# A change to a kernel

A Trainium2 kernel in Tile for eight cores. Each change is traced through the code before it is run; then its result is given, and at the end why.

## The inputs

From the reference program:

~~~python
D_MODEL = 1024
BATCH = 1
SEQ = 512
DEPTH = 2
HEAD_DIM = 64
N_HEADS = D_MODEL // HEAD_DIM
A_KV_HEADS = 4
CMP_BLOCK = 32
CMP_STRIDE = 16
CMP_HIDDEN = 256
SEL_BLOCK = 64
N_SELECT = 16
WINDOW_A = 512
QUERY_BLOCK = 128
B_KV_HEADS = 2
WINDOW_B = 128
N_A_LAYERS = max(1, DEPTH // 2)
D_FF = 2816
CONV_WIDTH = 3
ROPE_THETA = 10000.0
EPS = 1e-6
NEG = -1e30
FORCE = 1e6
A_SPLIT = [N_HEADS * HEAD_DIM] + [A_KV_HEADS * HEAD_DIM] * 6 + [3 * N_HEADS]
A_IN_COLS = sum(A_SPLIT)
kernel_name = 'hybrid_nsa_swa_sink_yoco_convffn'
_drawn_inputs = setup_float32
def setup_float32(seed: int = 0) -> dict:
    key = jax.random.key(0)
    ks = jax.random.split(key, 18)
    d = D_MODEL
    n_a = N_A_LAYERS
    n_b = DEPTH - N_A_LAYERS
    f32 = jnp.float32
    def w(k, shape, fan_in):
        return jax.random.normal(k, shape, f32) * (fan_in ** -0.5)
    def gain(k, shape):
        return 1.0 + 0.02 * jax.random.normal(k, shape, f32)
    return {
        'x': jax.random.normal(ks[0], (BATCH, SEQ, d), f32),
        'norm_attn': gain(ks[1], (DEPTH, d)),
        'norm_ffn': gain(ks[2], (DEPTH, d)),
        'a_w_in': w(ks[3], (n_a, d, A_IN_COLS), d),
        'a_cmp_pos': 0.1 * jax.random.normal(ks[4], (n_a, 2, CMP_BLOCK, HEAD_DIM), f32),
        'a_cmp_w1': w(ks[5], (n_a, 2, CMP_BLOCK * HEAD_DIM, CMP_HIDDEN), CMP_BLOCK * HEAD_DIM),
        'a_cmp_w2': w(ks[6], (n_a, 2, CMP_HIDDEN, HEAD_DIM), CMP_HIDDEN),
        'a_w_out': w(ks[7], (n_a, d, d), d),
        'kv_norm': gain(ks[8], (d,)),
        'b_w_kv': w(ks[9], (d, 2 * B_KV_HEADS * HEAD_DIM), d),
        'b_w_q': w(ks[10], (n_b, d, d), d),
        'b_sinks': jax.random.normal(ks[11], (n_b, N_HEADS), f32),
        'b_w_out': w(ks[12], (n_b, d, d), d),
        'ffn_w_in': w(ks[13], (DEPTH, d, 2 * D_FF), d),
        'ffn_conv_w': w(ks[14], (DEPTH, CONV_WIDTH, 2 * D_FF), CONV_WIDTH),
        'ffn_conv_b': 0.02 * jax.random.normal(ks[15], (DEPTH, 2 * D_FF), f32),
        'ffn_w_out': w(ks[16], (DEPTH, D_FF, d), D_FF),
        'final_norm': gain(ks[17], (d,)),
    }
def setup_float32(seed=0):
    import zlib
    import numpy as np
    out = dict(_drawn_inputs(seed))
    spreads = {}
    factors = {'norm_attn': 7.632,
     'norm_ffn': 2.674,
     'kv_norm': 8.0,
     'b_sinks': 31.344,
     'ffn_conv_b': 2.68,
     'final_norm': 8.248}
    for name, (base, spread) in spreads.items():
        noise = np.random.default_rng([zlib.crc32(name.encode()), seed]).standard_normal(out[name].shape)
        drawn = base * np.exp(spread * noise) if base else spread * noise
        out[name] = jnp.asarray(drawn.astype(out[name].dtype))
    for name, factor in factors.items():
        out[name] = (out[name] * factor).astype(out[name].dtype)
    return out
def setup_inputs():
    return {k: jnp.asarray(v).astype(jnp.bfloat16) for k, v in setup_float32(0).items()}
~~~

## The kernel

This version passes the check below.

~~~python
from contextlib import ExitStack
import numpy as np
import ml_dtypes
import concourse.bass as bass
from concourse import mybir
dt = mybir.dt
ALU = mybir.AluOpType
AF = mybir.ActivationFunctionType
AX = mybir.AxisListType
BF, F16, F32 = dt.bfloat16, dt.float16, dt.float32
P = 128
T = 4
NCH = 2
CT = T // NCH
TK = CT * 16
CW = CT * 128
G8 = [list(range(8))]
NEG = -1e30
EPS = 1e-6
MT = [(0, 128), (128, 128), (256, 96)]
def input_shard_spec():
    return {}
def _tables():
    half = 32
    inv = np.float32(10000.0) ** (-np.arange(half, dtype=np.float32) / np.float32(half))
    ang = np.arange(512, dtype=np.float32)[:, None] * inv[None, :]
    cos = np.cos(ang).astype(np.float32).reshape(4, 128, 32).transpose(1, 0, 2)
    sin = np.sin(ang).astype(np.float32).reshape(4, 128, 32).transpose(1, 0, 2)
    sins = np.concatenate([-sin, sin], axis=2)
    cang = (np.arange(32, dtype=np.float32) * 16 + 31)[:, None] * inv[None, :]
    ccos = np.zeros((128, 32), np.float32)
    csin = np.zeros((128, 64), np.float32)
    ccos[:32] = 0.5 * np.cos(cang)
    csin[:32, :32] = -0.5 * np.sin(cang)
    csin[:32, 32:] = 0.5 * np.sin(cang)
    row = (np.arange(128) >= 31).astype(np.float32)[:, None]
    ident = np.eye(128, dtype=np.float32)
    c32 = np.concatenate(
        [cos.reshape(128, 128), sins.reshape(128, 256), ccos, csin, row, ident], axis=1
    )
    q = np.arange(128)[:, None]
    k = np.arange(128)[None, :]
    prev = np.where(k > q, 0.0, NEG)
    cur = np.where(k <= q, 0.0, NEG)
    cm = np.zeros((128, 4, 32))
    for t in range(4):
        e = np.arange(32)[None, :] * 16 + 31
        cm[:, t, :] = np.where(e <= t * 128 + q, 0.0, NEG)
    bfm = np.concatenate([ident, prev, cur, cm.reshape(128, 128)], axis=1).astype(ml_dtypes.bfloat16)
    sel = (np.arange(128)[:, None] % 16 == np.arange(16)[None, :]).astype(np.float16)
    f16m = np.concatenate([ident.astype(np.float16), sel], axis=1)
    c16 = np.concatenate([bfm, f16m.view(ml_dtypes.bfloat16)], axis=1)
    return np.ascontiguousarray(c32), np.ascontiguousarray(c16)
def kernel(tc, ins, outs):
    nc = tc.nc
    V, S, PE, PO, SY = nc.vector, nc.scalar, nc.tensor, nc.gpsimd, nc.sync
    dbg = ins.get("_dbg", {})
    pid = SY.partition_id()
    grp = pid // 2
    grpB = pid // 4
    c32, c16 = _tables()
    c32d = nc.inline_tensor(c32, name="c32")
    c16d = nc.inline_tensor(c16, name="c16")
    with tc.sbuf_pool(name="w", bufs=1) as wp, tc.sbuf_pool(name="a", bufs=1) as ap_, \
            tc.sbuf_pool(name="r", bufs=3) as rp, \
            tc.psum_pool(name="mm", bufs=3) as pmm, tc.psum_pool(name="ps", bufs=3) as pss, \
            tc.psum_pool(name="po", bufs=2) as poo, ExitStack() as es_:
        early = ExitStack()
        ep = early.enter_context(tc.sbuf_pool(name="e", bufs=1))
        def et(shape, d, name):
            return ep.tile(shape, d, name=name)
        def wt(shape, d, name):
            return wp.tile(shape, d, name=name)
        def mm(shape, d=F32, name="mm"):
            return pmm.tile(shape, d, name="mmt", tag="mm")
        def ds(a, n):
            return bass.ds(a, n)
        xs = [et([P, 1024], BF, f"x{t}") for t in range(T)]
        x2 = ins["x"][0]
        wA = et([P, 8, 518], BF, "wA")
        wv3 = ins["a_w_in"][0].rearrange("(k p) c -> p k c", p=P)
        k16 = wt([P, c16.shape[1]], BF, "k16")
        gn = wt([48, P], BF, "gn")
        def ld_wa(i):
            base = [1536, 2048, 1024, 1280, 1792, 2304][i]
            SY.dma_start(out=wA[:, :, 128 + 64 * i:192 + 64 * i], in_=wv3[:, :, ds(grp * 64 + base, 64)])
        wmt = wt([P, 512], BF, "wmt")
        PO.memset(wmt[:], 0.0)
        S.dma_start(out=k16[:], in_=c16d[:, :])
        SY.dma_start(out=wA[:, :, 0:128], in_=wv3[:, :, ds(pid * 128, 128)])
        S.dma_start(out=gn[0:16, :], in_=ins["norm_attn"][:, :].rearrange("l (k p) -> (l k) p", p=P))
        ld_wa(0)
        S.dma_start(out=gn[16:32, :], in_=ins["norm_ffn"][:, :].rearrange("l (k p) -> (l k) p", p=P))
        ld_wa(1)
        S.dma_start(out=gn[32:40, :], in_=ins["kv_norm"][:].rearrange("(k p) -> k p", p=P))
        S.dma_start(out=gn[40:48, :], in_=ins["final_norm"][:].rearrange("(k p) -> k p", p=P))
        for t in range(T):
            SY.dma_start(out=xs[t][:], in_=x2[t * P:(t + 1) * P, :])
        k32 = wt([P, c32.shape[1]], F32, "k32")
        SY.dma_start(out=k32[:], in_=c32d[:, :])
        for i in range(2, 6):
            ld_wa(i)
        SY.dma_start(out=wA[:, :, 512:518], in_=wv3[:, :, ds(pid * 6 + 2560, 6)])
        w1 = et([P, 32, 256], BF, "w1")
        for a in range(2):
            SY.dma_start(out=w1[64 * a:64 * a + 64, :, :],
                         in_=ins["a_cmp_w1"][0, a].rearrange("(i d) h -> d i h", d=64))
        posn = wt([32, 2, 64], BF, "posn")
        SY.dma_start(out=posn[:], in_=ins["a_cmp_pos"][0].rearrange("a i d -> i a d"))
        w2 = wt([P, 2, 2, 64], BF, "w2")
        for a in range(2):
            SY.dma_start(out=w2[:, a, :, :], in_=ins["a_cmp_w2"][0, a].rearrange("(h p) d -> p h d", p=P))
        xo = [wt([TK, 1024], BF, f"xo{c}") for c in range(NCH)]
        for t in range(T):
            SY.dma_start(out=xo[t // CT][16 * (t % CT):16 * (t % CT) + 16, :], in_=x2[ds(pid * 16 + t * P, 16), :])
        wo = [wt([P, 8, 1024], BF, "wo0"), None]
        SY.dma_start(out=wo[0][:], in_=ins["a_w_out"][0].rearrange("(k p) c -> p k c", p=P))
        fin = [wt([P, 8, 704], BF, "fin0"), None]
        fout = [wt([P, 3, 1024], BF, "fout0"), None]
        cvn = wt([8, 704], BF, "cvn")
        def load_ffn(l):
            v = ins["ffn_w_in"][l].rearrange("(k p) c -> p k c", p=P)
            for s in range(2):
                SY.dma_start(out=fin[l][:, :, 352 * s:352 * s + 352], in_=v[:, :, ds(pid * 352 + 2816 * s, 352)])
            o = ins["ffn_w_out"][l]
            SY.dma_start(out=fout[l][:, 0:2, :], in_=o[ds(pid * 352, 256), :].rearrange("(k p) c -> p k c", p=P))
            SY.dma_start(out=fout[l][0:96, 2, :], in_=o[ds(pid * 352 + 256, 96), :])
        for l in range(2):
            for s in range(2):
                SY.dma_start(out=cvn[4 * l:4 * l + 3, 352 * s:352 * s + 352],
                             in_=ins["ffn_conv_w"][l][:, ds(pid * 352 + 2816 * s, 352)])
                SY.dma_start(out=cvn[4 * l + 3:4 * l + 4, 352 * s:352 * s + 352],
                             in_=ins["ffn_conv_b"][l:l + 1, ds(pid * 352 + 2816 * s, 352)])
        load_ffn(0)
        wB = wt([P, 8, 256], BF, "wB")
        SY.dma_start(out=wB[:, :, 0:128], in_=ins["b_w_q"][0].rearrange("(k p) c -> p k c", p=P)[:, :, ds(pid * 128, 128)])
        bkv = ins["b_w_kv"][:, :].rearrange("(k p) c -> p k c", p=P)
        for s in range(2):
            SY.dma_start(out=wB[:, :, 128 + 64 * s:192 + 64 * s], in_=bkv[:, :, ds(grpB * 64 + 128 * s, 64)])
        snk = wt([P, 2], BF, "snk")
        SY.dma_start(out=snk[:], in_=ins["b_sinks"][0, ds(pid * 2, 2)].partition_broadcast(P))
        identb = k16[:, 0:128]
        mprev = k16[:, 128:256]
        mcur = k16[:, 256:384]
        mband = k16[:, 128:384]
        def cmask(t):
            return k16[:, 384 + 32 * t:384 + 32 * t + 31]
        ident16 = k16[:, 512:640].bitcast(F16)
        sel = k16[:, 640:656].bitcast(F16)
        cos = k32[:, 0:128].rearrange("p (t d) -> p t d", t=4)
        sins = k32[:, 128:384].rearrange("p (t d) -> p t d", t=4)
        ccos = k32[:, 384:416]
        csin = k32[:, 416:480]
        rowv = k32[:, 480:481]
        identf = k32[:, 481:609]
        ones = wt([P, P], BF, "ones")
        V.memset(ones[:], 1.0 / 1024.0)
        gT = wt([P, 48], F32, "gT")
        pg = mm([P, 48], BF)
        PE.transpose(pg[:], gn[:], identb[0:48, 0:48])
        S.copy(gT[:], pg[:])
        cv = wt([P, 6, 8], F32, "cv")
        def conv_params():
            for s in range(2):
                for m, (o, n) in enumerate(MT):
                    pc = mm([P, 8], BF)
                    PE.transpose(pc[0:n, :], cvn[0:8, 352 * s + o:352 * s + o + n], identb[0:8, 0:8])
                    if s == 0:
                        S.copy(cv[0:n, m, :], pc[0:n, :])
                    else:
                        S.mul(cv[0:n, 3 + m, :], pc[0:n, :], 0.5)
        def g_ap(i, w):
            return gT[:, 8 * i:8 * i + 8].unsqueeze(2).to_broadcast([P, 8, w])
        def rsqrt(out, x, n):
            y = rp.tile([P, n], F32, name="rsy", tag=f"rsy{n}", bufs=2)
            a = rp.tile([P, n], F32, name="rsa", tag=f"rsa{n}", bufs=2)
            yi = y[:].bitcast(dt.int32)
            V.tensor_scalar(out=yi, in0=x.bitcast(dt.int32), scalar1=1, scalar2=None, op0=ALU.arith_shift_right)
            V.tensor_scalar(out=yi, in0=yi, scalar1=-1.0, scalar2=1597463007.0, op0=ALU.mult, op1=ALU.add)
            for i in range(2):
                V.tensor_tensor(out=a[:], in0=y[:], in1=y[:], op=ALU.mult)
                V.scalar_tensor_tensor(out=a[:], in0=a[:], scalar=-0.5, in1=x, op0=ALU.mult, op1=ALU.mult)
                V.scalar_tensor_tensor(out=out if i else y[:], in0=a[:], scalar=1.5, in1=y[:], op0=ALU.add, op1=ALU.mult)
        xT = [et([P, 8, P], BF, f"xT{t}") for t in range(T)]
        ssq = wt([P, T], F32, "ssq")
        rstd = wt([P, T], F32, "rstd")
        hrstd = wt([P, T], F32, "hrstd")
        junk = ep.tile([P, 1024], BF, name="junk", tag="junk", bufs=1)
        msq = wt([P, T], F32, "msq")
        whi = et([P, 8, 256], F16, "whi")
        wlo = et([P, 8, 256], F16, "wlo")
        wvv = et([P, 8, 262], F16, "wvv")
        for k in range(8):
            g = gT[:, k:k + 1]
            S.mul(whi[:, k, :], wA[:, k, 0:256], g)
            V.scalar_tensor_tensor(out=wlo[:, k, :], in0=wA[:, k, 0:256], scalar=g, in1=whi[:, k, :],
                                   op0=ALU.mult, op1=ALU.subtract)
        def x_t(t):
            pt = mm([P, 8, P], BF)
            for k in range(8):
                PE.transpose(pt[:, k, :], xs[t][:, k * P:(k + 1) * P], identb)
            V.tensor_copy(xT[t][:], pt[:])
            S.activation(junk[:], xs[t][:], AF.Square, accum_out=ssq[:, t:t + 1])
        for t in range(T):
            x_t(t)
        V.tensor_scalar(out=msq[:], in0=ssq[:], scalar1=1.0 / 1024.0, scalar2=EPS, op0=ALU.mult, op1=ALU.add)
        rsqrt(rstd[:], msq[:], T)
        V.tensor_scalar(out=hrstd[:], in0=rstd[:], scalar1=0.5, scalar2=None, op0=ALU.mult)
        for k in range(8):
            if k < 4:
                PO.tensor_scalar(out=wvv[:, k, :], in0=wA[:, k, 256:518], scalar1=gT[:, k:k + 1], scalar2=None, op0=ALU.mult)
            else:
                S.mul(wvv[:, k, :], wA[:, k, 256:518], gT[:, k:k + 1])
        cosr = et([P, T, 32], F32, "cosr")
        sinr = et([P, T, 64], F32, "sinr")
        qA = [wt([P, 2, P], F16, f"qA{t}") for t in range(T)]
        kT = wt([P, 4, 512], F16, "kT")
        vsb = [wt([P, 256], F16, f"vsb{t}") for t in range(T)]
        gates = [wt([P, 6], F32, f"gates{t}") for t in range(T)]
        kv = wt([P, 544], F16, "kv")
        pas = [None] * T
        def proj_qk(ts):
            for t in ts:
                pas[t] = pss.tile([P, 4, 2, 32], F32, name="pas", tag="s")
            for k in range(8):
                for w in (whi, wlo):
                    for t in ts:
                        PE.matmul(pas[t][:], xT[t][:, k, :], w[:, k, :], start=k == 0 and w is whi, stop=k == 7 and w is wlo)
        def rope_a(t):
            V.tensor_scalar(out=cosr[:, t, :], in0=cos[:, t, :], scalar1=rstd[:, t:t + 1], scalar2=None, op0=ALU.mult)
            V.tensor_scalar(out=sinr[:, t, :], in0=sins[:, t, :], scalar1=rstd[:, t:t + 1], scalar2=None, op0=ALU.mult)
            pa = pas[t]
            t1 = rp.tile([P, 4, 2, 32], F32, name="t1", tag="t1", bufs=2)
            t2 = rp.tile([P, 4, 2, 32], F32, name="t2", tag="t2", bufs=2)
            cb = cosr[:, t, :].unsqueeze(1).unsqueeze(1).to_broadcast([P, 4, 2, 32])
            V.tensor_tensor(out=t1[:], in0=pa[:], in1=cb, op=ALU.mult)
            for hf in range(2):
                V.tensor_tensor(out=t2[:, :, hf, :], in0=pa[:, :, 1 - hf, :],
                                in1=sinr[:, t, 32 * hf:32 * hf + 32].unsqueeze(1).to_broadcast([P, 4, 32]), op=ALU.mult)
            sm = ep.tile([P, 4, 64], F32, name="sm", tag="sm", bufs=2)
            V.tensor_tensor(out=sm[:], in0=t1[:].rearrange("p h s d -> p h (s d)"),
                            in1=t2[:].rearrange("p h s d -> p h (s d)"), op=ALU.add)
            qk = ep.tile([P, 12, 64], F16, name="qk", tag="qk", bufs=2)
            ksb = sm[:, 2:4, :].unsqueeze(2).to_broadcast([P, 2, 2, 64])
            khi = qk[:, 4:8, :].rearrange("p (b u) d -> p b u d", u=2)
            klo = qk[:, 8:12, :].rearrange("p (b u) d -> p b u d", u=2)
            S.copy(qk[:, 0:4:2, :], sm[:, 0:2, :])
            S.copy(khi, ksb)
            PO.tensor_tensor(out=qk[:, 1:4:2, :], in0=sm[:, 0:2, :], in1=qk[:, 0:4:2, :], op=ALU.subtract)
            for u in range(2):
                PO.tensor_tensor(out=klo[:, :, u, :], in0=sm[:, 2:4, :], in1=khi[:, :, u, :], op=ALU.subtract)
            pq = mm([P, 6, P], F16)
            for i in range(6):
                PE.transpose(pq[:, i, :], qk[:, 2 * i:2 * i + 2, :].rearrange("p a d -> p (a d)"), ident16)
            S.mul(qA[t][:], pq[:, 0:2, :], 0.125)
            V.tensor_copy(kT[:, :, t * P:(t + 1) * P], pq[:, 2:6, :])
        def proj_v(t):
            pv = mm([P, 262])
            for k in range(8):
                PE.matmul(pv[:], xT[t][:, k, :], wvv[:, k, :], start=k == 0, stop=k == 7)
            S.mul(vsb[t][:, 0:128], pv[:, 0:128], rstd[:, t:t + 1])
            S.mul(vsb[t][:, 128:256], pv[:, 128:256], rstd[:, t:t + 1])
            th = rp.tile([P, 6], F32, name="gth", tag="gth")
            S.activation(th[:], pv[:, 256:262], AF.Tanh, scale=hrstd[:, t:t + 1])
            V.tensor_scalar(out=gates[t][:], in0=th[:], scalar1=0.5, scalar2=0.5, op0=ALU.mult, op1=ALU.add)
            if t == 0:
                V.tensor_scalar(out=gates[t][:, 0:6:3], in0=gates[t][:, 0:6:3], scalar1=rowv, scalar2=None, op0=ALU.mult)
            pk = mm([P, P], F16)
            PE.transpose(pk[:], vsb[t][:, 0:128], ident16)
            V.tensor_copy(kv[:, t * P:(t + 1) * P], pk[:])
        proj_qk((0, 1))
        rope_a(0)
        rope_a(1)
        proj_qk((2, 3))
        for t in range(T):
            proj_v(t)
        rope_a(2)
        rope_a(3)
        hb = wt([P, 4], F32, "hb")
        z = wt([P, 4, 31], F32, "z")
        zz = wt([P, 4, 31], F32, "zz")
        hid = wt([P, 4, 31], F16, "hid")
        vcc = wt([31, 64], F16, "vcc")
        c1 = wt([31, 2, 32], F32, "c1")
        c2 = wt([31, 2, 32], F32, "c2")
        kcd = wt([31, 64], F32, "kcd")
        kcx = wt([31, 4, 64], F16, "kcx")
        kccT = wt([P, 2, 31], F16, "kccT")
        def compress():
            ppos = mm([P, 32], BF)
            PE.transpose(ppos[:], posn[:].rearrange("i a d -> i (a d)"), identb[0:32, 0:32])
            V.tensor_copy(kv[:, 512:544], ppos[:])
            phids = [mm([P, 2, 33]) for _ in range(2)]
            for hf in range(2):
                for i in range(32):
                    for a in range(2):
                        o = 64 * a
                        PE.matmul(phids[a][:, hf, :], w1[o:o + 64, i, hf * P:hf * P + P],
                                  kv[o:o + 64, i:i + 16 * 32 + 1:16], start=i == 0, stop=i == 31)
            for a in range(2):
                V.tensor_copy(hb[:, 2 * a:2 * a + 2], phids[a][:, :, 32])
                V.tensor_tensor(out=z[:, 2 * a:2 * a + 2, :], in0=phids[a][:, :, 0:31],
                                in1=hb[:, 2 * a:2 * a + 2].unsqueeze(2).to_broadcast([P, 2, 31]), op=ALU.add)
            V.tensor_tensor(out=zz[:], in0=z[:], in1=z[:], op=ALU.mult)
            V.tensor_scalar(out=zz[:], in0=zz[:], scalar1=0.044715, scalar2=1.0, op0=ALU.mult, op1=ALU.add)
            V.tensor_tensor(out=zz[:], in0=zz[:], in1=z[:], op=ALU.mult)
            S.activation(zz[:], zz[:], AF.Tanh, scale=0.7978845608028654)
            V.scalar_tensor_tensor(out=hid[:], in0=zz[:], scalar=1.0, in1=z[:], op0=ALU.add, op1=ALU.mult)
            pkc = mm([P, 2, 2, 32])
            for a in range(2):
                for hf in range(2):
                    PE.matmul(pkc[0:31, a, :, :], hid[:, 2 * a + hf, :], w2[:, a, hf, :], start=hf == 0, stop=hf == 1)
            S.mul(vcc[:], pkc[0:31, 1, :, :].rearrange("p s d -> p (s d)"), 0.5)
            V.tensor_tensor(out=c1[:], in0=pkc[0:31, 0, :, :], in1=ccos[0:31, :].unsqueeze(1).to_broadcast([31, 2, 32]), op=ALU.mult)
            for hf in range(2):
                V.tensor_tensor(out=c2[:, hf, :], in0=pkc[0:31, 0, 1 - hf, :], in1=csin[0:31, 32 * hf:32 * hf + 32], op=ALU.mult)
            V.tensor_tensor(out=kcd[:], in0=c1[:].rearrange("p s d -> p (s d)"), in1=c2[:].rearrange("p s d -> p (s d)"), op=ALU.add)
            kcb = kcd[:].unsqueeze(1).to_broadcast([31, 2, 64])
            V.tensor_copy(kcx[:, 0:2, :], kcb)
            V.tensor_tensor(out=kcx[:, 2:4, :], in0=kcb, in1=kcx[:, 0:2, :], op=ALU.subtract)
            pkt = mm([P, 2, 32], F16)
            for i in range(2):
                PE.transpose(pkt[:, i, 0:31], kcx[:, 2 * i:2 * i + 2, :].rearrange("p a d -> p (a d)"), ident16[0:31, 0:31])
            V.tensor_copy(kccT[:], pkt[:, :, 0:31])
            conv_params()
        gB = wt([P, 8, 256], F16, "gB")
        snf = wt([P, 2], F32, "snf")
        nsnk = wt([P, 2], F32, "nsnk")
        def scale_b():
            for k in range(8):
                PO.tensor_scalar(out=gB[:, k, 0:128], in0=wB[:, k, 0:128], scalar1=gT[:, 8 + k:9 + k], scalar2=None, op0=ALU.mult)
                PO.tensor_scalar(out=gB[:, k, 128:256], in0=wB[:, k, 128:256], scalar1=gT[:, 32 + k:33 + k], scalar2=None, op0=ALU.mult)
            PO.tensor_copy(snf[:], snk[:])
            PO.tensor_scalar(out=nsnk[:], in0=snk[:], scalar1=-1.0, scalar2=None, op0=ALU.mult)
        flip = [0]
        def evac(out, in_):
            flip[0] ^= 1
            if flip[0]:
                V.tensor_copy(out, in_)
            else:
                S.copy(out, in_)
        def pv_unit(po, units, vs):
            n = len(units)
            kn = units[0][2]
            pe_ = mm([P, 512], F16)
            for i, (E, o, kn) in enumerate(units):
                PE.transpose(pe_[0:kn, i * P:i * P + P], E[:, o:o + kn], ident16)
            es = rp.tile([P, 512], F16, name="es", tag="es", bufs=3)
            evac(es[0:kn, 0:n * P], pe_[0:kn, 0:n * P])
            for i, (dst, v, st, sp) in enumerate(vs):
                PE.matmul(dst, es[0:kn, i * P:i * P + P], v, start=st, stop=sp)
        osb = [[wt([P, 8, CT, 16], F16, f"osb{l}{c}") for c in range(NCH)] for l in range(2)]
        A = {}
        def scores_a(t):
            nk = (t + 1) * P
            den = rp.tile([P, 2, 3], F32, name="den", tag="den", bufs=4)
            nm = rp.tile([P, 2, 3], F32, name="nm", tag="nm", bufs=4)
            po = poo.tile([P, 2, 3, 64], F32, name="po", tag="po")
            A[t] = (den, nm, po, {})
            per = max(1, 512 // nk)
            units = [(h, br) for br in (1, 2) for h in range(2)]
            for g in range(0, 4, per):
                ps = pss.tile([P, 512], F32, name="psS", tag="s")
                us = units[g:g + per]
                for i, (h, br) in enumerate(us):
                    pp = ps[:, i * nk:(i + 1) * nk]
                    PE.matmul(pp, qA[t][:, h, :], kT[:, br - 1, 0:nk], start=True, stop=False)
                    PE.matmul(pp, qA[t][:, h, :], kT[:, br + 1, 0:nk], start=False, stop=False)
                    PE.matmul(ps[:, (i + 1) * nk - P:(i + 1) * nk], identb, mcur, start=False, stop=True)
                nmu = rp.tile([P, 4], F32, name="nmu", tag="nmu", bufs=6)
                V.tensor_reduce(out=nmu[:, 0:len(us)], in_=ps[:, 0:len(us) * nk].rearrange("p (u k) -> p u k", k=nk),
                                axis=AX.X, op=ALU.max, negate=True)
                for i, (h, br) in enumerate(us):
                    E = rp.tile([P, 512], F16, name="E", tag="E", bufs=8)
                    S.activation(E[:, 0:nk], ps[:, i * nk:(i + 1) * nk], AF.Exp, bias=nmu[:, i:i + 1], accum_out=den[:, h, br:br + 1])
                    A[t][3][h, br] = E
        def pv_a(t):
            den, nm, po, Es = A[t]
            for br in (1, 2):
                for h in range(2):
                    E = Es[h, br]
                    pv_unit(po, [(E, b * P, P) for b in range(t + 1)],
                            [(po[:, h, br, :], vsb[b][:, 64 * (br + 1):64 * (br + 2)], b == 0, b == t) for b in range(t + 1)])
        def cmp_a(t):
            den, nm, po, Es = A[t]
            ps = pss.tile([P, 2, 31], F32, name="psC", tag="s")
            for h in range(2):
                PE.matmul(ps[:, h, :], qA[t][:, h, :], kccT[:, 0, :], start=True, stop=False)
                PE.matmul(ps[:, h, :], qA[t][:, h, :], kccT[:, 1, :], start=False, stop=False)
                PE.matmul(ps[:, h, :], identb, cmask(t), start=False, stop=True)
            V.tensor_reduce(out=nm[:, 0:2, 0], in_=ps[:], axis=AX.X, op=ALU.max, negate=True)
            E = rp.tile([P, 2, 32], F16, name="Ec", tag="Ec", bufs=4)
            for h in range(2):
                S.activation(E[:, h, 0:31], ps[:, h, :], AF.Exp, bias=nm[:, h, 0:1], accum_out=den[:, h, 0:1])
            r = rp.tile([P, 2, 3], F32, name="r", tag="r")
            V.reciprocal(r[:], den[:])
            V.tensor_tensor(out=r[:], in0=r[:], in1=gates[t][:].rearrange("p (h b) -> p h b", b=3), op=ALU.mult)
            pv_unit(po, [(E[:, h, :], 0, 31) for h in range(2)], [(po[:, h, 0, :], vcc[:, :], True, True) for h in range(2)])
            o3 = rp.tile([P, 2, 3, 64], F32, name="o3", tag="o3", bufs=1)
            V.tensor_tensor(out=o3[:], in0=po[:], in1=r[:].unsqueeze(3).to_broadcast([P, 2, 3, 64]), op=ALU.mult)
            oa = rp.tile([P, 2, 64], F32, name="oa", tag="oa", bufs=2)
            V.tensor_tensor(out=oa[:], in0=o3[:, :, 0, :], in1=o3[:, :, 1, :], op=ALU.add)
            on = rp.tile([P, 2, 64], F16, name="on", tag="on", bufs=2)
            V.tensor_tensor(out=on[:], in0=oa[:], in1=o3[:, :, 2, :], op=ALU.add)
            o_t(0, t, on)
        def o_t(l, t, on):
            pt = mm([P, 8, 16], F16)
            PE.transpose(pt[:].rearrange("p s j -> p (s j)"), on[:].rearrange("p h d -> p (h d)"), ident16)
            S.copy(osb[l][t // CT][:, :, t % CT, :], pt[:])
        def exchange(dst, src, **kw):
            with tc.collective(replica_groups=G8, shared_outs=[dst], sems=1) as cc:
                inc = cc.remote_dma_broadcast_einops(dst, src, remote_sem=cc.sems[0], **kw)
                cc.wait_inc(cc.sems[0], inc, acquire=[dst])
        orv = [[wt([P, 8, TK], F16, f"orv{l}{c}") for c in range(NCH)] for l in range(2)]
        hsb = [wt([P, 8, TK], F32, f"hsb{c}") for c in range(NCH)]
        evy = [wt([P, 8, 8, CT, 16], F16, f"evy{c}") for c in range(NCH)]
        prv = [wt([P, CT, 1024], F16, f"prv{c}") for c in range(NCH)]
        def ex_o(l, c):
            exchange(orv[l][c][:], osb[l][c][:].rearrange("p s t j -> p s (t j)"), rearrange="R p S f -> S p R f")
        def ex_h(c, hn):
            exchange(evy[c][:].rearrange("p r k t j -> p r (k t j)"), hn[:].rearrange("p k f -> p (k f)"), repeat="R p f -> S p R f")
        def normed(hsrc, gi):
            sq = rp.tile([P, 8, TK], BF, name="sq", tag="sq", bufs=2)
            S.activation(sq[:], hsrc, AF.Square)
            pz = mm([P, TK])
            for k in range(8):
                PE.matmul(pz[:], ones[:], sq[:, k, :], start=k == 0, stop=k == 7)
            rs = rp.tile([P, TK], F32, name="rs", tag="rs", bufs=2)
            ms = rp.tile([P, TK], F32, name="ms", tag="ms", bufs=2)
            V.tensor_scalar(out=ms[:], in0=pz[:], scalar1=EPS, scalar2=None, op0=ALU.add)
            rsqrt(rs[:], ms[:], TK)
            hg = hsrc
            if gi is not None:
                hgt = rp.tile([P, 8, TK], F32, name="hg", tag="hg", bufs=2)
                V.tensor_tensor(out=hgt[:], in0=hsrc, in1=g_ap(gi, TK), op=ALU.mult)
                hg = hgt[:]
            return hg, rs[:].unsqueeze(1).to_broadcast([P, 8, TK])
        def norm_send(c, hsrc, gi):
            hg, rb = normed(hsrc, gi)
            hn = rp.tile([P, 8, TK], F16, name="hn", tag="hn", bufs=2)
            V.tensor_tensor(out=hn[:], in0=hg, in1=rb, op=ALU.mult)
            ex_h(c, hn)
        def out_proj(l, c):
            ph = mm([P, 8, TK])
            for d in range(8):
                for r_ in range(8):
                    PE.matmul(ph[:, d, :], wo[l][:, r_, d * P:(d + 1) * P], orv[l][c][:, r_, :],
                              start=r_ == 0, stop=l == 1 and r_ == 7)
                if l == 0:
                    PE.matmul(ph[:, d, :], xo[c][:, d * P:(d + 1) * P], identb[0:TK, 0:TK], start=False, stop=True)
            if l == 0:
                S.copy(hsb[c][:], ph[:])
            else:
                V.tensor_tensor(out=hsb[c][:], in0=ph[:], in1=hsb[c][:], op=ALU.add)
            norm_send(c, hsb[c][:], 2 + l)
        u16 = [wt([P, 514], F16, f"u{m}") for m in range(6)]
        for m in range(6):
            PO.memset(u16[m][:, 0:2], 0.0)
        ACTS = {}
        def ffn_in(l, c, ms=(0, 1, 2)):
            acts = ACTS.setdefault((l, c), [])
            for m in ms:
                o, n = MT[m]
                cc = []
                for s in range(2):
                    mi = 3 * s + m
                    pu = mm([P, CT, 8, 16])
                    for k in range(8):
                        PE.matmul(pu[0:n], fin[l][:, k, 352 * s + o:352 * s + o + n],
                                  evy[c][:, :, k, :, :].rearrange("p r t j -> p t r j"), start=k == 0, stop=k == 7)
                    pf = pu[0:n].rearrange("p t r j -> p (t r j)")
                    u = u16[mi]
                    S.copy(u[0:n, 2 + c * CW:2 + (c + 1) * CW], pf)
                    def cw(i):
                        return cv[0:n, mi, 4 * l + i:4 * l + i + 1]
                    t0 = rp.tile([P, CW], F32, name="t0", tag="t0", bufs=4)
                    S.activation(t0[0:n], pf, AF.Identity, bias=cw(3), scale=cw(2))
                    V.scalar_tensor_tensor(out=t0[0:n], in0=u[0:n, 1 + c * CW:1 + (c + 1) * CW], scalar=cw(1), in1=t0[0:n],
                                           op0=ALU.mult, op1=ALU.add)
                    co = rp.tile([P, CW], F16, name="co", tag="co", bufs=3)
                    V.scalar_tensor_tensor(out=co[0:n], in0=u[0:n, c * CW:(c + 1) * CW], scalar=cw(0), in1=t0[0:n],
                                           op0=ALU.mult, op1=ALU.add)
                    cc.append(co)
                th = rp.tile([P, CW], F16, name="th", tag="th", bufs=2)
                S.activation(th[0:n], cc[0][0:n], AF.Tanh, scale=0.5)
                sg = rp.tile([P, CW], F16, name="sg", tag="sg", bufs=2)
                V.scalar_tensor_tensor(out=sg[0:n], in0=th[0:n], scalar=1.0, in1=cc[0][0:n], op0=ALU.add, op1=ALU.mult)
                act = rp.tile([P, CW], F16, name=f"act{m}", tag=f"act{m}", bufs=2)
                V.tensor_tensor(out=act[0:n], in0=sg[0:n], in1=cc[1][0:n], op=ALU.mult)
                acts.append(act)
        def ffn_out(l, c):
            acts = ACTS[l, c]
            part = rp.tile([P, CT, 1024], F16, name="part", tag="part", bufs=2)
            for tt in range(CT):
                for hf in range(2):
                    pp = pss.tile([P, 512], F32, name="pp", tag="s")
                    for m, (o, n) in enumerate(MT):
                        PE.matmul(pp[:], acts[m][0:n, tt * P:(tt + 1) * P], fout[l][0:n, m, hf * 512:hf * 512 + 512],
                                  start=m == 0, stop=m == 2)
                    evac(part[:, tt, hf * 512:hf * 512 + 512], pp[:])
            exchange(prv[c][:], part[:], rearrange="R (S j) t d -> S (R j) t d")
        def reduce_h(c):
            ph = mm([P, 8, CT, 16])
            for d in range(8):
                for tt in range(CT):
                    PE.matmul(ph[:, d, tt, :], prv[c][:, tt, d * P:(d + 1) * P], sel, start=True, stop=True)
            V.tensor_tensor(out=hsb[c][:], in0=ph[:].rearrange("p k t j -> p k (t j)"), in1=hsb[c][:], op=ALU.add)
        qTB = [wt([P, P], F16, f"qTB{t}") for t in range(T)]
        kTB = wt([P, 512], F16, "kTB")
        vB = [wt([P, 64], F16, f"vB{t}") for t in range(T)]
        def proj_b(c):
            for tt in range(CT):
                t = c * CT + tt
                pb = mm([P, 4, 2, 32])
                ht = rp.tile([P, 8, 8, 16], F16, name="ht", tag="ht", bufs=2)
                V.tensor_copy(ht[:], evy[c][:, :, :, tt, :].rearrange("p r k j -> p k r j"))
                for k in range(8):
                    PE.matmul(pb[:], ht[:, k, :, :].rearrange("p r j -> p (r j)"), gB[:, k, :], start=k == 0, stop=k == 7)
                t1 = rp.tile([P, 4, 2, 32], F32, name="t1", tag="t1", bufs=2)
                t2 = rp.tile([P, 4, 2, 32], F32, name="t2", tag="t2", bufs=2)
                V.tensor_tensor(out=t1[:, 0:3], in0=pb[:, 0:3],
                                in1=cos[:, t, :].unsqueeze(1).unsqueeze(1).to_broadcast([P, 3, 2, 32]), op=ALU.mult)
                for hf in range(2):
                    V.tensor_tensor(out=t2[:, 0:3, hf, :], in0=pb[:, 0:3, 1 - hf, :],
                                    in1=sins[:, t, 32 * hf:32 * hf + 32].unsqueeze(1).to_broadcast([P, 3, 32]), op=ALU.mult)
                S.copy(vB[t][:], pb[:, 3, :, :].rearrange("p s d -> p (s d)"))
                qk = rp.tile([P, 4, 64], F16, name="qkB", tag="qkB")
                a1 = t1[:].rearrange("p h s d -> p h (s d)")
                a2 = t2[:].rearrange("p h s d -> p h (s d)")
                V.tensor_tensor(out=qk[:, 0:3, :], in0=a1[:, 0:3, :], in1=a2[:, 0:3, :], op=ALU.add)
                V.tensor_copy(qk[:, 3, :], qk[:, 2, :])
                pq = mm([P, 2, P], F16)
                for i in range(2):
                    PE.transpose(pq[:, i, :], qk[:, 2 * i:2 * i + 2, :].rearrange("p a d -> p (a d)"), ident16)
                S.mul(qTB[t][:], pq[:, 0, :], 0.125)
                V.tensor_copy(kTB[:, t * P:(t + 1) * P], pq[:, 1, :])
        def attn_b(t):
            den = rp.tile([P, 2], F32, name="denB", tag="denB")
            nm = rp.tile([P, 2], F32, name="nmB", tag="nmB")
            es = rp.tile([P, 2], F32, name="esB", tag="esB")
            blocks = [t - 1, t] if t else [0]
            n = len(blocks) * P
            pl, Es = [], []
            for h in range(2):
                hs = slice(64 * h, 64 * h + 64)
                ps = pss.tile([P, 512], F32, name="psS", tag="s")
                PE.matmul(ps[:, 0:n], qTB[t][hs, :], kTB[hs, blocks[0] * P:(t + 1) * P], start=True, stop=False)
                PE.matmul(ps[:, 0:n], identb, mband if t else mcur, start=False, stop=True)
                V.tensor_reduce(out=nm[:, h:h + 1], in_=ps[:, 0:n], axis=AX.X, op=ALU.max, negate=True)
                V.tensor_tensor(out=nm[:, h:h + 1], in0=nm[:, h:h + 1], in1=nsnk[:, h:h + 1], op=ALU.min)
                E = rp.tile([P, 512], F16, name="E", tag="E", bufs=8)
                S.activation(E[:, 0:n], ps[:, 0:n], AF.Exp, bias=nm[:, h:h + 1], accum_out=den[:, h:h + 1])
                S.activation(es[:, h:h + 1], snf[:, h:h + 1], AF.Exp, bias=nm[:, h:h + 1])
                Es.append(E)
            V.tensor_tensor(out=den[:], in0=den[:], in1=es[:], op=ALU.add)
            r = rp.tile([P, 2], F32, name="rB", tag="rB")
            V.reciprocal(r[:], den[:])
            po = poo.tile([P, 2, 64], F32, name="po", tag="po")
            nb = len(blocks)
            units = [(Es[h], i * P, P) for h in range(2) for i in range(nb)]
            pv_unit(po, units, [(po[:, h, :], vB[b][:], i == 0, i == nb - 1) for h in range(2) for i, b in enumerate(blocks)])
            on = rp.tile([P, 2, 64], F16, name="on", tag="on", bufs=2)
            V.tensor_tensor(out=on[:], in0=po[:], in1=r[:].unsqueeze(2).to_broadcast([P, 2, 64]), op=ALU.mult)
            o_t(1, t, on)
        def final(c):
            hg, rb = normed(hsb[c][:], 5)
            ho = rp.tile([P, 8, TK], F32, name="ho", tag="ho", bufs=2)
            V.tensor_tensor(out=ho[:], in0=hg, in1=rb, op=ALU.mult)
            fn = lp.tile([16, CT, 1024], BF, name="fn", tag="fn", bufs=2)
            for tt in range(CT):
                for hf in range(2):
                    pf = mm([16, 512])
                    for d in range(4):
                        PE.transpose(pf[:, d * P:(d + 1) * P], ho[:, 4 * hf + d, tt * 16:tt * 16 + 16], identf)
                    evac(fn[:, tt, hf * 512:hf * 512 + 512], pf[:])
            exchange(fo[c][:], fn[:], repeat="R j t d -> S (R j) t d")
            SY.dma_start(out=outs[0][0].rearrange("(t p) d -> p t d", p=P)[:, c * CT:(c + 1) * CT, :], in_=fo[c][:])
        early.close()
        lp = es_.enter_context(tc.sbuf_pool(name="l", bufs=1, reuse_waits="tile"))
        wo[1] = lp.tile([P, 8, 1024], BF, name="wo1")
        fin[1] = lp.tile([P, 8, 704], BF, name="fin1")
        fout[1] = lp.tile([P, 3, 1024], BF, name="fout1")
        fo = [lp.tile([P, CT, 1024], BF, name=f"fo{c}") for c in range(NCH)]
        def gate(dst, src):
            V.tensor_copy(dst, src)
        compress()
        scores_a(0)
        scores_a(1)
        pv_a(0)
        pv_a(1)
        cmp_a(0)
        cmp_a(1)
        ex_o(0, 0)
        scores_a(2)
        pv_a(2)
        out_proj(0, 0)
        cmp_a(2)
        scores_a(3)
        pv_a(3)
        cmp_a(3)
        ex_o(0, 1)
        ffn_in(0, 0, (0, 1))
        out_proj(0, 1)
        ffn_in(0, 0, (2,))
        ffn_out(0, 0)
        scale_b()
        gate(wo[1][:, 0, 0:1], evy[0][:, 0, 0, 0, 0:1])
        SY.dma_start(out=wo[1][:], in_=ins["b_w_out"][0].rearrange("(k p) c -> p k c", p=P))
        gate(fin[1][:, 0, 0:1], evy[1][:, 0, 0, 0, 0:1])
        gate(fin[1][:, 0, 352:353], evy[1][:, 0, 0, 0, 0:1])
        gate(fout[1][:, 0, 0:1], evy[1][:, 0, 0, 0, 0:1])
        gate(fout[1][:, 2, 0:1], evy[1][:, 0, 0, 0, 0:1])
        load_ffn(1)
        ffn_in(0, 1, (0, 1))
        reduce_h(0)
        norm_send(0, hsb[0][:], None)
        ffn_in(0, 1, (2,))
        ffn_out(0, 1)
        proj_b(0)
        attn_b(0)
        attn_b(1)
        reduce_h(1)
        norm_send(1, hsb[1][:], None)
        ex_o(1, 0)
        out_proj(1, 0)
        proj_b(1)
        attn_b(2)
        attn_b(3)
        ex_o(1, 1)
        ffn_in(1, 0, (0, 1))
        out_proj(1, 1)
        ffn_in(1, 0, (2,))
        ffn_out(1, 0)
        ffn_in(1, 1, (0, 1))
        reduce_h(0)
        ffn_in(1, 1, (2,))
        ffn_out(1, 1)
        final(0)
        reduce_h(1)
        final(1)
~~~

## The check

Each version is built for the chip and then run in the instruction-level simulator with its race detector on. The run must end, and the outputs must be finite and agree with the reference within bounds. A version can fail by a data race, a semaphore race, a deadlock, NaN or inf, wrong values, a read of memory that it has not written, or a refusal by the build. The simulator fills memory that was never written with NaN and refuses most reads of bytes that still belong to an earlier tile. Tile gives a tile its slot at its first write; tiles of one tag take their slots in the order in which the code first writes them, while other ready work may be reordered; a deadlock over slots is found when the kernel is built. The race detector takes semaphore waits and drains, with what follows from them, as order. Queue order serves between TensorE's matmuls and transposes, except in the row-tile case below; on another engine it does not order a compute instruction's write after an earlier compute instruction's read, whatever the distance. It also counts as data races, when nothing orders them, two engines on one PSUM bank and 32-partition quadrant, reads included; two matmuls from different row tiles of one tiling mode into one bank and quadrant; and two Pool instructions in which different Q7 cores both read or both write the same 16 partitions, the cores being counted from each operand's start partition. A wait on an engine's compute instruction covers its earlier compute instructions. Most reads of SBUF or PSUM bytes last written under another tensor's name are refused, padding included.

## Change 1, to the kernel above

~~~diff
--- before.py
+++ after.py
@@ -17,6 +17,7 @@
 G8 = [list(range(8))]
 NEG = -1e30
 EPS = 1e-6
+RS = 64.0 / 9.0
 MT = [(0, 128), (128, 128), (256, 96)]
 def input_shard_spec():
     return {}
@@ -64,7 +65,7 @@
     with tc.sbuf_pool(name="w", bufs=1) as wp, tc.sbuf_pool(name="a", bufs=1) as ap_, \
             tc.sbuf_pool(name="r", bufs=3) as rp, \
             tc.psum_pool(name="mm", bufs=3) as pmm, tc.psum_pool(name="ps", bufs=3) as pss, \
-            tc.psum_pool(name="po", bufs=2) as poo, ExitStack() as es_:
+            tc.psum_pool(name="po", bufs=1) as poo, ExitStack() as es_:
         early = ExitStack()
         ep = early.enter_context(tc.sbuf_pool(name="e", bufs=1))
         def et(shape, d, name):
@@ -85,7 +86,15 @@
             base = [1536, 2048, 1024, 1280, 1792, 2304][i]
             SY.dma_start(out=wA[:, :, 128 + 64 * i:192 + 64 * i], in_=wv3[:, :, ds(grp * 64 + base, 64)])
         wmt = wt([P, 512], BF, "wmt")
-        PO.memset(wmt[:], 0.0)
+        V.memset(wmt[:], 0.0)
+        pob = [poo.tile([P, 512], F32, name=f"pob{i}") for i in range(2)]
+        def warm(n, rhs=None):
+            for i in range(n):
+                r_ = wmt[:, 0:128] if rhs is None else rhs
+                PE.matmul(pob[0][:, 384:384 + r_.shape[-1]], wmt[:, 0:128], r_, start=True, stop=True)
+        pw = mm([P, 512])
+        for i in range(12):
+            PE.matmul(pw[:], wmt[:, 0:128], wmt[:], start=True, stop=True)
         S.dma_start(out=k16[:], in_=c16d[:, :])
         SY.dma_start(out=wA[:, :, 0:128], in_=wv3[:, :, ds(pid * 128, 128)])
         S.dma_start(out=gn[0:16, :], in_=ins["norm_attn"][:, :].rearrange("l (k p) -> (l k) p", p=P))
@@ -155,6 +164,8 @@
         identf = k32[:, 481:609]
         ones = wt([P, P], BF, "ones")
         V.memset(ones[:], 1.0 / 1024.0)
+        for k in range(8):
+            warm(2, wA[:, k, 0:128])
         gT = wt([P, 48], F32, "gT")
         pg = mm([P, 48], BF)
         PE.transpose(pg[:], gn[:], identb[0:48, 0:48])
@@ -174,13 +185,12 @@
         def rsqrt(out, x, n):
             y = rp.tile([P, n], F32, name="rsy", tag=f"rsy{n}", bufs=2)
             a = rp.tile([P, n], F32, name="rsa", tag=f"rsa{n}", bufs=2)
-            yi = y[:].bitcast(dt.int32)
-            V.tensor_scalar(out=yi, in0=x.bitcast(dt.int32), scalar1=1, scalar2=None, op0=ALU.arith_shift_right)
-            V.tensor_scalar(out=yi, in0=yi, scalar1=-1.0, scalar2=1597463007.0, op0=ALU.mult, op1=ALU.add)
-            for i in range(2):
-                V.tensor_tensor(out=a[:], in0=y[:], in1=y[:], op=ALU.mult)
-                V.scalar_tensor_tensor(out=a[:], in0=a[:], scalar=-0.5, in1=x, op0=ALU.mult, op1=ALU.mult)
-                V.scalar_tensor_tensor(out=out if i else y[:], in0=a[:], scalar=1.5, in1=y[:], op0=ALU.add, op1=ALU.mult)
+            V.tensor_scalar(out=y[:].bitcast(dt.int32), in0=x.bitcast(dt.int32), scalar1=-0.5, scalar2=1597463007.0,
+                            op0=ALU.mult, op1=ALU.add)
+            V.tensor_tensor(out=a[:], in0=y[:], in1=y[:], op=ALU.mult)
+            V.tensor_tensor(out=a[:], in0=a[:], in1=x, op=ALU.mult)
+            V.scalar_tensor_tensor(out=a[:], in0=a[:], scalar=-10.0 / 3.0, in1=a[:], op0=ALU.add, op1=ALU.mult)
+            V.scalar_tensor_tensor(out=out, in0=a[:], scalar=5.0, in1=y[:], op0=ALU.add, op1=ALU.mult)
         xT = [et([P, 8, P], BF, f"xT{t}") for t in range(T)]
         ssq = wt([P, T], F32, "ssq")
         rstd = wt([P, T], F32, "rstd")
@@ -203,7 +213,7 @@
             S.activation(junk[:], xs[t][:], AF.Square, accum_out=ssq[:, t:t + 1])
         for t in range(T):
             x_t(t)
-        V.tensor_scalar(out=msq[:], in0=ssq[:], scalar1=1.0 / 1024.0, scalar2=EPS, op0=ALU.mult, op1=ALU.add)
+        V.tensor_scalar(out=msq[:], in0=ssq[:], scalar1=RS / 1024.0, scalar2=RS * EPS, op0=ALU.mult, op1=ALU.add)
         rsqrt(rstd[:], msq[:], T)
         V.tensor_scalar(out=hrstd[:], in0=rstd[:], scalar1=0.5, scalar2=None, op0=ALU.mult)
         for k in range(8):
@@ -355,7 +365,7 @@
             nk = (t + 1) * P
             den = rp.tile([P, 2, 3], F32, name="den", tag="den", bufs=4)
             nm = rp.tile([P, 2, 3], F32, name="nm", tag="nm", bufs=4)
-            po = poo.tile([P, 2, 3, 64], F32, name="po", tag="po")
+            po = pob[t % 2][:, 0:384].rearrange("p (h b d) -> p h b d", h=2, b=3)
             A[t] = (den, nm, po, {})
             per = max(1, 512 // nk)
             units = [(h, br) for br in (1, 2) for h in range(2)]
@@ -397,7 +407,7 @@
             V.tensor_tensor(out=r[:], in0=r[:], in1=gates[t][:].rearrange("p (h b) -> p h b", b=3), op=ALU.mult)
             pv_unit(po, [(E[:, h, :], 0, 31) for h in range(2)], [(po[:, h, 0, :], vcc[:, :], True, True) for h in range(2)])
             o3 = rp.tile([P, 2, 3, 64], F32, name="o3", tag="o3", bufs=1)
-            V.tensor_tensor(out=o3[:], in0=po[:], in1=r[:].unsqueeze(3).to_broadcast([P, 2, 3, 64]), op=ALU.mult)
+            V.tensor_tensor(out=o3[:], in0=po, in1=r[:].unsqueeze(3).to_broadcast([P, 2, 3, 64]), op=ALU.mult)
             oa = rp.tile([P, 2, 64], F32, name="oa", tag="oa", bufs=2)
             V.tensor_tensor(out=oa[:], in0=o3[:, :, 0, :], in1=o3[:, :, 1, :], op=ALU.add)
             on = rp.tile([P, 2, 64], F16, name="on", tag="on", bufs=2)
@@ -427,7 +437,7 @@
                 PE.matmul(pz[:], ones[:], sq[:, k, :], start=k == 0, stop=k == 7)
             rs = rp.tile([P, TK], F32, name="rs", tag="rs", bufs=2)
             ms = rp.tile([P, TK], F32, name="ms", tag="ms", bufs=2)
-            V.tensor_scalar(out=ms[:], in0=pz[:], scalar1=EPS, scalar2=None, op0=ALU.add)
+            V.tensor_scalar(out=ms[:], in0=pz[:], scalar1=EPS, scalar2=RS, op0=ALU.add, op1=ALU.mult)
             rsqrt(rs[:], ms[:], TK)
             hg = hsrc
             if gi is not None:
@@ -555,12 +565,12 @@
             V.tensor_tensor(out=den[:], in0=den[:], in1=es[:], op=ALU.add)
             r = rp.tile([P, 2], F32, name="rB", tag="rB")
             V.reciprocal(r[:], den[:])
-            po = poo.tile([P, 2, 64], F32, name="po", tag="po")
+            po = pob[t % 2][:, 0:128].rearrange("p (h d) -> p h d", h=2)
             nb = len(blocks)
             units = [(Es[h], i * P, P) for h in range(2) for i in range(nb)]
             pv_unit(po, units, [(po[:, h, :], vB[b][:], i == 0, i == nb - 1) for h in range(2) for i, b in enumerate(blocks)])
             on = rp.tile([P, 2, 64], F16, name="on", tag="on", bufs=2)
-            V.tensor_tensor(out=on[:], in0=po[:], in1=r[:].unsqueeze(2).to_broadcast([P, 2, 64]), op=ALU.mult)
+            V.tensor_tensor(out=on[:], in0=po, in1=r[:].unsqueeze(2).to_broadcast([P, 2, 64]), op=ALU.mult)
             o_t(1, t, on)
         def final(c):
             hg, rb = normed(hsb[c][:], 5)
~~~

### Trace

1. The diff, in order:
- `RS = 64.0 / 9.0` is a new constant.
- The `po` pool goes from `bufs=2` to `bufs=1`.
- The `wmt` memset moves from Pool to Vector.
- Two PSUM tiles `pob0`, `pob1` of [128, 512] fp32 are added, with a helper `warm` writing `pob[0][:, 384:...]`.
- Twelve matmuls write a new `pw` of tag `mm`.
- Sixteen `warm` matmuls read `wA[:, k, 0:128]`.
- `rsqrt` becomes one seed instruction and four others.
- `msq` and `ms` are scaled by `RS`.
- `po` in `scores_a` and `attn_b` becomes a view of `pob[t % 2]`, and two reads change from `po[:]` to `po`.

2. PSUM space. `mm` holds 3 banks and `ps` holds 3. The `po` pool now has two differently named tiles at one buffer each. A [128, 512] fp32 tile is 2048 bytes per partition, exactly one bank. The total is 3 + 3 + 2 = 8 banks, the chip's count. Do the two names share one slot? The passing pools with `bufs=1` hold `x0`..`x3` and `osb..` simultaneously by name, so each name has its own slot. No slot rotates in this pool any more.

3. `wmt` and `pw`. `V.memset(wmt[:], 0.0)` is written before any matmul reads `wmt`, under the same name, and Tile adds the wait. `pw` is 512 fp32 columns, one bank; K = 128, M = 128, N = 512 is within the limit. Every one of the 12 has `start=True, stop=True`. Nothing reads `pw`, so its slot frees after the last matmul, and `pg`, two tiles of other work later at most, can take an `mm` slot. All are bf16 operands from SBUF into fp32 PSUM, legal for TensorE.

4. `warm(2, wA[:, k, 0:128])`. For k = 0, 4, 7 the rhs is [128, 128], so the output is columns 384:512, within the tile. The bytes come from `SY.dma_start(out=wA[:, :, 0:128], ...)`, issued earlier in the code under the same name. `wA` lives in the pool `e`, closed only at `early.close()`, and the reads are traced before that. The products are zero and never read.

5. Can a `warm` matmul disturb an accumulation in bank `pob0`? Its `start=True` clears the written-bits of the whole bank on all four quadrants, as the Trainium skill's PSUM page states. It would matter only between the first and last matmul of a group such as `po[:, h, br, :]`. The first such group, in `pv_a(0)`, needs E, hence `qA`, `kT`, `whi`. Each `whi[:, k, :]` reads `wA` columns 0:256, including the same columns, and the pv matmuls come far later in the same queue. The `warm` calls need only `wmt` and `wA`; all 16 are written and ready before that chain. For t = 0 the groups have one matmul each anyway, so the first multi-matmul group in `pob0` is at t = 2, later still. Closed.

6. Sharing of `pob[0]` by t = 0 and t = 2 (and `pob[1]` by 1 and 3). Previously the slot wait ordered these; which line orders them now? `cmp_a(0)` reads `in0=po`, columns 0:384, in `o3`; `pv_a(2)` stands after it and writes `po[:, h, br, :]`, which overlaps. Tile tracks that write after read on one tile and adds the wait. For `pob[1]`, `cmp_a(1)` precedes `pv_a(3)`. `attn_b(0)` writes columns 0:128 after `cmp_a(2)` has read them, and `attn_b(2)` follows `attn_b(0)`'s read. No Vector read of this bank meets a TensorE write unordered.

7. Groups inside one bank. In `pv_a(3)` each (h, br) issues b = 0..3 with start at 0 and stop at 3 before the next begins; the later start clears bits of a finished group only. `cmp_a` adds `po[:, h, 0, :]` with start and stop together. `attn_b` runs h = 0 over its blocks, then h = 1. All six [64]-column blocks are written before `o3` reads them. The K = 31 matmuls and the K = 128 ones all start at partition 0, so no two row positions meet in this bank.

8. Could the new dependency close a cycle with slots? `pv_a(2)`'s matmul waits for `o3` of t = 0. That read depends on `cmp_a(0)`, whose `mm`, `Ec`, `es` and `psC` tiles are first written earlier in code. Nothing in `cmp_a(0)` waits for t = 2. The E count is 8 for t = 0, 1; the 4 of t = 2 wait only for `pv_a(0)`. No cycle.

9. Views. `pob[t % 2][:, 0:384].rearrange("p (h b d) -> p h b d", h=2, b=3)` gives [128, 2, 3, 64], and indexing `po[:, h, br, :]` on an access pattern is legal. `[:, 0:128]` gives [128, 2, 64]. `in0=po` matches `r` broadcast; each Vector instruction has one PSUM input.

10. `rsqrt` arithmetic. With x = RS·v and y ≈ x^-0.5, a = y²x, then (a − 10/3)·a, then (a + 5)·y. At a = 1 this is (8/3)·y, and y = (3/8)·v^-0.5, giving v^-0.5. Both callers scale: `msq` uses RS/1024 and RS·EPS; `ms` is (pz + EPS)·RS. The seed is 1597463007 − 0.5·bits; Vector converts integers to fp32, as its skill page says, losing at most about 64 in the integer, which is negligible. Intermediate values near 1.06e9 fit int32.

11. Precision. For v near 1, x = 7.11; mantissa 1.778 gives seed 0.772 against 0.75, h ≈ −0.058, error (5/16)·h³ ≈ 6e-5, worst about 1e-4. Attention logits reach the hundreds, so a shift near 0.02 on the largest is possible, but it is nearly common to all tokens because their mean squares are close. In-place use of `a` is element by element.

12. Nothing found fails. The riskiest new access is `pv_a(2)` writing `pob[0]` after t = 0; the `o3` read of the same tile, earlier in code, closes it. The residual doubt is the shorter `rsqrt` against unseen bounds. The forecast is a pass.

Verdict before the run: it passes the check (chance of passing: 88 in 100).

### Result

The version passed the check.

## Why change 1 passed

A near version read memory that it had not written, or went out of bounds:

~~~text
concourse.bass_interp.WorkerFailure: Worker process crashed during simulation: 1 (exit code 1), 2 (exit code 1), 3 (exit code 1), 4 (exit code 1), 5 (exit code 1), 6 (exit code 1), 7 (exit code 1)
Worker 1 raised RuntimeError: Attempt to read data for sbuf tensor wA_121 (id: 10) accessed memory that's uninitialized
(The other workers' errors are in this exception's `raised`, and on stderr.)
~~~

From that version to this one:

~~~diff
--- before.py
+++ after.py
@@ -96,7 +96,4 @@
         for i in range(12):
             PE.matmul(pw[:], wmt[:, 0:128], wmt[:], start=True, stop=True)
-        for k in range(8):
-            for i in range(2):
-                warm(1, wA[:, k, 0:128])
         S.dma_start(out=k16[:], in_=c16d[:, :])
         SY.dma_start(out=wA[:, :, 0:128], in_=wv3[:, :, ds(pid * 128, 128)])
@@ -168,4 +165,6 @@
         ones = wt([P, P], BF, "ones")
         V.memset(ones[:], 1.0 / 1024.0)
+        for k in range(8):
+            warm(2, wA[:, k, 0:128])
         gT = wt([P, 48], F32, "gT")
         pg = mm([P, 48], BF)
~~~

The place most easily broken is `warm(2, wA[:, k, 0:128])`, which reads weights only to feed discarded products. In this version it stands after `V.memset(ones[:], 1.0 / 1024.0)`, well after `SY.dma_start(out=wA[:, :, 0:128], in_=wv3[:, :, ds(pid * 128, 128)])`. The read therefore follows its writer in the code, and Tile makes the matmuls wait for that DMA.

The near version had the same sixteen matmuls, as `warm(1, wA[:, k, 0:128])` twice per `k`, before that `dma_start`. A read traced before the only write has no earlier writer to wait for, and the simulator refused it: `sbuf tensor wA_121` held memory "that's uninitialized". The message names the tensor but not the instruction; that it is the `warm` read follows from the two hunks, which alone differ. The deciding rule comes from the code's order and the check's rule on unwritten reads. That the products are never used does not excuse the read.

The other new sharing, `pob[t % 2]`, holds because the `o3` multiply with `in0=po` for t = 0 is written before `pv_a(2)`, and `warm` touches only columns 384 to 511, before any group in `pob[0]`.

On a chip. No chip run of this version is shown, and a pass in the simulator leaves that open.

The trace in hindsight. The forecast was right. Step 4 decided it: it named the `wA` DMA as the writer, earlier in the code under the same name. Steps 6 and 7 close the shared banks. In step 10, the immediate 1597463007 rounds by 33 in fp32, and for x near 7.1 the input rounding can add 32, 65 in all, negligible. Step 11's "seed 0.772 against 0.75" is false, both numbers being doubled: for x = 7.11 the seed is about 0.386 against 0.375, the 3/8 of step 10. The ratio is the same, so its error still recounts: a is about 1.059, so (5/16) times 0.059 cubed is about 6e-5. Its logit sizes and the near-common shift are guesses; the pass settles that the shorter `rsqrt` stays within the bounds for these inputs. It also settles that the two-tile `po` pool builds.

To carry over. When dummy matmuls are added to keep TensorE busy, check that each operand's write stands earlier in the code than the dummy read; in Tile a read written before its DMA has nothing to wait for, even if its product is discarded.
